# A change to a kernel

A Trainium2 kernel in raw Bass. Each change is traced through the code before it is run; then its result is given, and at the end why.

## The inputs

From the reference program:

~~~python
D_MODEL = 1024
BATCH = 1
SEQ = 256
DEPTH = 2
MEM_LEN = 256
CONV_CH = D_MODEL // 4
CONV_WIDTH = 31
CONV_PAD = (CONV_WIDTH - 1) // 2
DIFF_HEADS = 4
DIFF_W = D_MODEL // 2
DIFF_DV = DIFF_W // DIFF_HEADS
DIFF_DH = DIFF_DV // 2
DIFF_QK_W = DIFF_HEADS * 2 * DIFF_DH
MEM_HEADS = 4
MEM_W = D_MODEL // 4
MEM_DH = MEM_W // MEM_HEADS
MIX_W = CONV_CH + DIFF_W + MEM_W
IN_W = 2 * CONV_CH + 2 * DIFF_QK_W + DIFF_W + MEM_W
D_FF = 4 * D_MODEL
N_BUCKETS = 32
MAX_DISTANCE = 128
Q_BLOCK = 128
ALPHA = (2.0 * DEPTH) ** 0.25
BETA = (8.0 * DEPTH) ** -0.25
LN_EPS = 1e-5
DEPTH_2 = 1
CHUNK = 64
EPS = 1e-6
ATTN_HEADS = 16
HEAD_DIM = 64
Q_RANK = 256
KV_RANK = 128
IDX_HEADS = 16
IDX_DIM = 64
TOPK_MAX = 256
NUM_BUCKETS = 32
D_INNER = 2 * D_MODEL
SSD_HEADDIM = 64
SSD_HEADS = D_INNER // SSD_HEADDIM
SSD_GROUPS = 8
D_STATE = 128
CONV_W = 4
CONV_DIM = D_INNER + 2 * SSD_GROUPS * D_STATE
D_FF_2 = -(-8 * D_MODEL // (3 * 256)) * 256
IN_COLS = int(sum(IN_SIZES))
def setup_inputs(seed=0):
    out = dict(first_inputs(seed))
    for name, value in second_inputs(seed + 1).items():
        if name != "x":
            out[name + "_2"] = value
    return out
def setup_inputs(seed=0):
    import zlib
    import numpy as np
    out = dict(_drawn_inputs(seed))
    spreads = {}
    factors = {'conv_b': 7.12,
     'conv_ln_g': 8.0,
     'conv_ln_b': 8.0,
     'lambda_q1': 3.715,
     'lambda_k1': 3.048,
     'lambda_q2': 4.105,
     'lambda_k2': 4.213,
     'diff_norm_g': 8.0,
     'post_norm_mix_2': 3.797,
     'pre_norm_ffn_2': 2.833,
     'post_norm_ffn_2': 4.113,
     'q_norm_2': 5.859,
     'kv_norm_2': 8.0,
     'rel_bias_2': 4.253,
     'kidx_norm_2': 6.589,
     'conv_b_2': 8.0,
     'd_skip_2': 3.568,
     'ssd_norm_2': 4.002}
    for name, (base, spread) in spreads.items():
        noise = np.random.default_rng([zlib.crc32(name.encode()), seed]).standard_normal(out[name].shape)
        drawn = base * np.exp(spread * noise) if base else spread * noise
        out[name] = __import__('jax').numpy.asarray(drawn.astype(out[name].dtype))
    for name, factor in factors.items():
        out[name] = (out[name] * factor).astype(out[name].dtype)
    return out
~~~

## The kernel

This version passes the check below. Parts that the changes do not touch are left out, as marked.

~~~python
from contextlib import ExitStack
import numpy as np
import concourse.bass as bass
from concourse import mybir
ALU = mybir.AluOpType
ACT = mybir.ActivationFunctionType
F32 = mybir.dt.float32
I32 = mybir.dt.int32
X = mybir.AxisListType.X
P = 128
T = 256
TT = T // P
D = 1024
DC = D // P
DEPTH = 2
# ... lines 16 to 18 left out
PAD = TAPS // 2
# ... lines 20 to 23 left out
ACCS = 4
# ... lines 25 to 28 left out
LAYER_ACCS = 20
OUT_BANKS = (2, 3, 0, 1)
H, Q = T // 2, UCOLS // 2
UP_UNITS, DOWN_UNITS = FF // UCOLS, 2 * (FF // (UROWS * P))
FFN_UNITS = UP_UNITS + DOWN_UNITS
GROUPS = UP_UNITS + 2
STEPS = 12
DIFF_STEPS = 8
HEAD_ACCS = 12
# ... lines 38 to 68 left out
SSD_HEADS = 32
SSD_GROUPS = 8
# ... lines 71 to 75 left out
FIRST2 = 16 - (STEPS2 + 2) // 2
KEPT = 384
# ... lines 78 to 111 left out
ATTN_T = 4 * DEPTH * FFN_UNITS
TAIL_T = ATTN_T + 8
TAIL_G = DEPTH * GROUPS + 2
# ... lines 115 to 118 left out
    before = 16 * DEPTH * LAYER_UNITS // RING
# ... lines 120 to 122 left out
        self.engine, self.semaphore, self.n = engine, semaphore, 0
# ... lines 124 to 131 left out
def build(nc, a, out, stop=None):
    with ExitStack() as ctx:
        def sb(name, shape, dt=F32):
            return ctx.enter_context(nc.sbuf_tensor(name, shape, dt))
        def sem(name):
            return ctx.enter_context(nc.semaphore(name))
        ring = sb("ring", [P, RING, UROWS, UCOLS])
        ident = sb("ident", [P, P])
# ... lines 140 to 147 left out
        ysq = sb("ysq", [P, DC, T])
# ... lines 149 to 160 left out
        upad = sb("upad", [P, 2, T + 2 * PAD])
        cst = st
        rst = stw
        work = sb("work", [P, 14, T])
# ... lines 165 to 167 left out
        tri = sb("tri", [P, KEPT])
# ... lines 169 to 180 left out
        adm = sb("adm", [P, TT, T])
        per_head = sb("per_head", [P, 3, SSD_HEADS])
        expa = sb("expa", [P, SSD_HEADS])
# ... lines 184 to 190 left out
        pre = sb("pre", [P, 2, 2, T + TAPS2 - 1])
        top = sb("top", [P, TT, 8])
        dtv = sb("dtv", [P, TT, SSD_HEADS])
        dte = sb("dte", [P, TT, SSD_HEADS])
# ... lines 195 to 201 stand in the diff
        latsq = [big[:, 22:24, :], big[:, 24:26, :]]
        latr = [big[:, 26:28, :], big[:, 28:29, :]]
        isc, iwork = big[:, 12:14, :], big[:, 14:16, :]
        relu2 = work[:, 0:8, :].rearrange("p (a b) t -> p a b t", a=4)
        bias2 = hid[:, :, :].rearrange("p (t h) s -> p t h s", t=TT)
        xtok2 = hid[:, 0:16, :].rearrange("p a b -> p (a b)").rearrange("p (t d) -> p t d", t=TT)
# ... lines 208 to 211 left out
        dec = ysq[:, 0:6, :].rearrange("p a b -> p (a b)").rearrange("p (i l) -> p i l", i=4)
        mat = work[:, 0:12, :].rearrange("p a b -> p (a b)").rearrange("p (u i l) -> p u i l", u=2, i=4)
        ztmp = work[:, 0:4, :].rearrange("p (a b) t -> p a b t", a=2)
# ... lines 215 to 222 left out
        prow = ysq[:, 0:3, :].rearrange("p a (b c) -> p (a b) c", c=P)
# ... lines 224 to 229 left out
        mv = sb("mv", [P, TT, 2])
        rs0 = sb("rs0", [P, TT])
        xtok = hid[:, 0:8, :].rearrange("p a b -> p (a b)").rearrange("p (t d) -> p t d", t=TT)
        mtok = hid[:, 8:16, :].rearrange("p a b -> p (a b)").rearrange("p (t d) -> p t d", t=TT)
# ... lines 234 to 239 stand in the diff
        scr = [ctx.enter_context(nc.psum_tensor(f"scr{i}", [P, 2, T], F32)) for i in range(2)]
        ptb = ctx.enter_context(nc.psum_tensor("ptb", [P, 4, P], F32))
        pvw = ctx.enter_context(nc.psum_tensor("pvw", [P, 4, P], F32))
        pvb = pvw[:, 0:2, :]
        pv_z = pvw[:, :, :].rearrange("p (h a) b -> p h (a b)", h=2)
# ... lines 245 to 250 left out
        back_low, back_high = scr[0][:, :, :].rearrange("p a b -> p (a b)"), ptb[:, :, :].rearrange("p a b -> p (a b)")
# ... lines 252 to 272 left out
        attn_t = [flat12(t) for t in (hid[:, 0:12, :], hid[:, 16:28, :])]
        sattn = mid[:, 0:8, :].rearrange("p a b -> p (a b)").rearrange("p (i k t) -> p i k t", i=4, k=4)
# ... lines 275 to 292 left out
        mem_half_in, warm_ready, mem_full, mem_copied, coef_full, coef_ready = map(sem, (
            "mem_half_in", "warm_ready", "mem_full", "mem_copied", "coef_full", "coef_ready"))
        consts_in, x_in, mem_in, small_in, bias_out, bias_in = map(sem, (
# ... lines 296 to 298 left out
        filled = sem("filled")
        drained = sem("drained")
# ... lines 301 to 314 left out
        conv_done, cstat, csub, csq_ready, cnorm, cexp = map(sem, (
            "conv_done", "cstat", "csub", "csq_ready", "cnorm", "cexp"))
        y_ready, rstd_ready, yn_ready = map(sem, ("y_ready", "rstd_ready", "yn_ready"))
        out_ready, stored = sem("out_ready"), sem("stored")
        xb_ready, tok_full, mean_ready, tok_rstd, nmr_ready = map(sem, ("xb_ready", "tok_full", "mean_ready", "tok_rstd", "nmr_ready"))
        ytok_low, ytok_high, back_low_full, back_high_full, xlow_ready, xhigh_ready = map(sem, (
            "ytok_low", "ytok_high", "back_low_full", "back_high_full", "xlow_ready", "xhigh_ready"))
        rows_in, xaff_ready, mean2_ready, tok2_rstd, nmr2_ready = map(sem, (
            "rows_in", "xaff_ready", "mean2_ready", "tok2_rstd", "nmr2_ready"))
        ytok2_low, ytok2_high, back2_low_full, back2_high_full, x2low_ready, x2high_ready = map(sem, (
            "ytok2_low", "ytok2_high", "back2_low_full", "back2_high_full", "x2low_ready", "x2high_ready"))
        t_ready, t_free, sx_ready, sh_ready = map(sem, ("t_ready", "t_free", "sx_ready", "sh_ready"))
        ma_full, mb_full, mc_full, mz_full = map(sem, ("ma_full", "mb_full", "mc_full", "mz_full"))
        ma_free, mb_free, mc_free, mz_free = map(sem, ("ma_free", "mb_free", "mc_free", "mz_free"))
        c_step, relu_done = sem("c_step"), sem("relu_done")
        gains_ready, gains_out, gains_in = map(sem, ("gains_ready", "gains_out", "gains_in"))
        ssq_ready, ssum_ready, rdown_ready, ygain_ready = map(sem, (
            "ssq_ready", "ssum_ready", "rdown_ready", "ygain_ready"))
        gate_done, mix_step, ms_full, ms_ln = map(sem, ("gate_done", "mix_step", "ms_full", "ms_ln"))
        pos_in, consts2_in = sem("pos_in"), sem("consts2_in")
        xsq_ready, h2_ready, lat_sq, lat_rstd, lat_ready = map(sem, ("xsq_ready", "h2_ready", "lat_sq", "lat_rstd", "lat_ready"))
        blk_ready, step_ready = sem("blk_ready"), sem("step_ready")
# ... lines 337 to 344 stand in the diff
        zsum_ready, ada_scaled, sattn_ready = sem("zsum_ready"), sem("ada_scaled"), sem("sattn_ready")
        xn_low, xn_high, turn_full, h2_low, h2_high = map(sem, (
            "xn_low", "xn_high", "turn_full", "h2_low", "h2_high"))
        mixsq_ready, mixsum_ready, rmix_ready, xsqt_ready, xsum_ready, rx_ready = map(sem, (
# ... lines 349 to 355 left out
        def _(sp):
# ... lines 357 to 371 left out
            sp.dma_start(ident[:, :], a["k_ident"]).then_inc(ident_in, 16)
# ... lines 373 to 414 left out
        def _(pool):
# ... lines 416 to 423 left out
            for g in range(4):
                pool.dma_start(posk[32 * g:32 * g + 32, :], positions[:, 64 * g:64 * g + 64].broadcast_to([32, 64])).then_inc(pos_in, 16)
            pool.dma_start(posq, positions.broadcast_to([P, T])).then_inc(pos_in, 16)
            for t in range(TT):
                pool.dma_start(post[:, t:t + 1], positions[:, t * P:(t + 1) * P].rearrange("o p -> p o")).then_inc(pos_in, 16)
            pool.wait_ge(drained, ACCS + 3)
            pool.dma_start(strip_rows, offs).then_inc(bias_out, 16)
            pool.wait_ge(bias_out, 16)
            for h in range(4):
                pool.dma_start(strips[h * P * 2 * T:(h + 1) * P * 2 * T].rearrange("(p j) -> p j", p=P),
                               strip_rows[h:h + 1, :].broadcast_to([P, 2 * T])).then_inc(bias_out, 16)
# ... lines 435 to 440 left out
            for l in range(DEPTH):
# ... lines 442 to 456 left out
                for q in range(4):
# ... lines 458 to 466 left out
                    pool.tensor_tensor(a21, a11, a21, ALU.subtract).then_inc(sh_ready, 1)
                    pool.tensor_tensor(s2, s1, a11, ALU.subtract).then_inc(sh_ready, 1)
                    pool.wait_ge(sh_ready, base + 3)
                    pool.tensor_tensor(s4, a12, s2, ALU.subtract).then_inc(sh_ready, 1)
            def token_sums2(base, a11, a12, a21, a22, s1, s2, s3, s4):
                pool.tensor_tensor(s1, a21, a22, ALU.add).then_inc(sh_ready, 1)
                pool.wait_ge(sh_ready, base + 1)
                pool.tensor_tensor(s3, a11, a21, ALU.subtract).then_inc(sh_ready, 1)
                pool.tensor_tensor(s2, s1, a11, ALU.subtract).then_inc(sh_ready, 1)
                pool.wait_ge(sh_ready, base + 3)
                pool.tensor_tensor(s4, a12, s2, ALU.subtract).then_inc(sh_ready, 1)
            pool.wait_ge(gains_ready, 1)
# ... lines 479 to 486 stand in the diff
            pool.wait_ge(gains_out, 16 * 2 * DC)
            pool.wait_ge(mc_full, TAIL_G + G_Z + 4)
            for w in range(2):
                pool.dma_start(gain_rows[w], gain_store[w:w + 1, :].rearrange("o (h d) -> o h d", h=2).broadcast_to([P, 2, 512])).then_inc(gains_in, 16)
# ... lines 491 to 497 left out
        def _(act):
            steps = Steps(act, act_seq)
            act.sem_inc(drained, ACCS)
# ... lines 501 to 511 left out
            bank = [0]
            def full():
                act.wait_ge(filled, bank[0] + 1)
                bank[0] += 1
                return acc[(bank[0] - 1) % ACCS]
            act.preload_act_table_set("natural_log_exp_and_others")
            for j in (0, 2):
                b = full()
                act.activation(memT[:, 2 * j:2 * j + 2, :], b[:, :, :], ACT.Copy).then_inc(drained, 1)
            b = full()
            act.activation(offs, b[0:4, :, :].rearrange("p a b -> p (a b)"), ACT.Copy).then_inc(drained, 1)
            act.wait_ge(xnorm, 1)
            steps.link(act.activation(rs0[:, :], mv[:, :, 1], ACT.Ln, bias=LN_EPS))
            act.activation(rs0[:, :], rs0[:, :], ACT.Exp, scale=-0.5).then_inc(xnorm_exp, 1)
            act.wait_ge(zeroed, 2)
            for i in range(2):
# ... lines 528 to 530 left out
                ins.then_inc(drained, 1)
            b = full()
            act.activation(pcol[:, 0:2, 0:127], b[:, :, 0:127], ACT.Copy).then_inc(drained, 1)
            for i, n in ((2, 123), (3, 128), (4, 33)):
                b = full()
                act.activation(pcol[:, i, 0:n], b[:, 0, 0:n], ACT.Copy).then_inc(drained, 1)
            act.wait_ge(drained, ACCS + 7)
            for j in range(4):
                b = full()
                for i in range(2):
# ... lines 541 to 543 left out
                    ins.then_inc(drained if i else x_ready, 1)
            full()
            act.activation(vm, pv_z.rearrange("p h n -> p (h n)"), ACT.Copy).then_inc(drained, 1)
            act.activation(silc[:, 0, :], pcol[:, 2, 115:123], ACT.Exp, scale=-1.0).then_inc(silc_exp, 1)
# ... lines 548 to 556 left out
            def weights_back(i, n):
                act.wait_ge(t_full, l * STEPS + i + 1)
                act.activation(pt[:, i % 2, 0:n, :], ptb[:, 0:n, :], ACT.Copy).then_inc(pt_ready, 1)
# ... lines 560 to 578 left out
            for l in range(DEPTH):
                bank[0] = 0
                def full():
                    act.wait_ge(filled, l * LAYER_ACCS + HEAD_ACCS + bank[0] + 1)
                    bank[0] += 1
                    return acc[(bank[0] - 1) % ACCS]
# ... lines 585 to 656 left out
                for t in range(TT):
# ... lines 658 to 664 left out
                    for c in range(4):
                        act.activation(x[:, c, t * P:(t + 1) * P], back_low[:, c * P:(c + 1) * P], ACT.Identity,
                                       scale=pc[:, 32 + c:33 + c], bias=pc[:, 40 + c:41 + c]).then_inc(xlow_ready, 1)
# ... lines 668 to 703 left out
                for t in range(TT):
                    act.wait_ge(back2_low_full, TT * l + t + 1)
                    for c in range(4):
                        act.activation(x[:, c, t * P:(t + 1) * P], back2[t][0][:, c * P:(c + 1) * P], ACT.Identity,
                                       scale=pc[:, 48 + c:49 + c], bias=pc[:, 56 + c:57 + c]).then_inc(x2low_ready, 1)
# ... lines 709 to 712 left out
            def copied(dst, src, func=ACT.Copy, **more):
                act.activation(dst, src, func, **more).then_inc(drained, 1)
            def own_drain():
                act.wait_ge(drained, DONE + bank[0])
            def inverse_rms2(n, scale=1.0, eps=RMS_EPS):
                act.wait_ge(ms_full, n)
                act.activation(stw[:, 0, :], ms, ACT.Ln, scale=scale, bias=eps).then_inc(ms_ln, 1)
                act.wait_ge(ms_ln, n)
                act.activation(stw[:, 1, :], stw[:, 0, :], ACT.Exp, scale=-0.5).then_inc(rstd_ready, 1)
# ... lines 722 to 734 left out
            for j in range(4):
                act.activation(ysq[:, 2 * j:2 * j + 2, :], x[:, 2 * j:2 * j + 2, :], ACT.Square).then_inc(xsq_ready, 1)
# ... lines 737 to 752 left out
            for i in range(2):
# ... lines 754 to 757 left out
                act.activation(latr[i], latr[i], ACT.Exp, scale=-0.5).then_inc(lat_rstd, 1)
            for ci in range(EARLY_BIAS, 8):
                bias_back(ci)
                if ci == EARLY_BIAS:
                    act.wait_ge(turn_full, 4)
                    for n in range(4):
                        act.activation(xtok_h[:, n // 2, n % 2, :], early_banks[n], ACT.Copy).then_inc(xn_low, 1)
# ... lines 765 to 771 left out
            def index_relu(p):
                act.wait_ge(i_full, p + 1)
                for m in range(2):
# ... lines 775 to 777 left out
                    act.activation(relu2[:, n % 4], scr[m][:, :, :], ACT.Relu).then_inc(relu_ready, 1)
# ... lines 779 to 783 left out
            for j in range(8):
                copied(q2[:, 2 * j:2 * j + 2, :], full()[:, :, :])
                index_relu(j)
            def output_back2(i):
                act.wait_ge(o_full, DEPTH * STEPS + i + 1)
                t, j = i // 8, i % 8
                act.activation(q2[:, 2 * j:2 * j + 2, t * P:(t + 1) * P], pvb[:, :, :], ACT.Copy).then_inc(o_drained, 1)
# ... lines 791 to 794 left out
                    weights_back(k - 1, 4)
                if 0 <= k - 2 < STEPS2:
                    output_back2(k - 2)
            for b2 in range(16):
# ... lines 799 to 811 stand in the diff
            for u in range(2):
                k = u - 2
# ... lines 814 to 825 stand in the diff
                    act.wait_ge(d_ready, 2 * g + u + 1)
                    act.activation(dec[:, 2 * u:2 * u + 2, :], dec[:, 2 * u:2 * u + 2, :], ACT.Exp).then_inc(dexp_ready, 1)
            decays(0)
            for g in range(SSD_GROUPS):
                b = full()
                if g < 4:
                    copied(sgb[:, 2 * g:2 * g + 2, :], b[:, :, :], ACT.Tanh, scale=0.5)
                else:
# ... lines 834 to 836 left out
                    copied(gtmp[:, 2 * (j % 2):2 * (j % 2) + 2, :], b[:, :, :], ACT.Tanh, scale=0.5)
                if g + 1 < SSD_GROUPS:
                    decays(g + 1)
                copied(ys[:, 2 * g:2 * g + 2, :], full()[:, :, :])
            def first_bank2(k):
                act.wait_ge(ma_full, TAIL_G + k + 1)
                act.wait_ge(mz_free, TAIL_G + k + 1)
                act.activation(quads[:, 6:8, :], acc[2 * ((k + 1) % 2)][:, :, :], ACT.Copy).then_inc(ma_free, 1)
            def combined(k):
                act.wait_ge(mz_free, TAIL_G + k + 2)
# ... lines 847 to 864 left out
            def row_rstd(total, total_ready, out_ap, out_sem):
                act.wait_ge(total_ready, 1)
                steps.link(act.activation(out_ap, total, ACT.Ln, scale=1.0 / D, bias=RMS_EPS))
                act.activation(out_ap, out_ap, ACT.Exp, scale=-0.5).then_inc(out_sem, 1)
# ... lines 869 to 879 left out
            def tile_rstd(t, total, total_ready, out_ap, out_sem):
                act.wait_ge(total_ready, t + 1)
                steps.link(act.activation(out_ap[:, t:t + 1], total[:, t:t + 1], ACT.Ln, scale=1.0 / D, bias=RMS_EPS))
                act.activation(out_ap[:, t:t + 1], out_ap[:, t:t + 1], ACT.Exp, scale=-0.5).then_inc(out_sem, 1)
            for t in range(TT):
# ... lines 885 to 900 left out
                act.activation(xn[:, t, 0, :], otok_h[:, t, 0, :], ACT.Copy, scale=rx[:, t:t + 1]).then_inc(xn_low, 1)
# ... lines 902 to 920 left out
        def _(dve):
            steps = Steps(dve, dve_seq)
            tt, ts, stt = dve.tensor_tensor, dve.tensor_scalar, dve.scalar_tensor_tensor
# ... lines 924 to 1094 left out
            for l in range(DEPTH):
# ... lines 1096 to 1130 left out
                for k in range(STEPS + 1):
# ... lines 1132 to 1140 left out
                    if k == 4:
                        dve.wait_ge(drained, done + 11)
                        tt(cy, cy, over(cst[:, 0, :], 2), ALU.subtract).then_inc(csub, 1)
# ... lines 1144 to 1191 left out
            def bank_out(n):
                dve.wait_ge(drained, DONE + n)
# ... lines 1194 to 1219 left out
            bank_out(21)
            dtb = per_head[:, 0:1, :].broadcast_to([P, TT, SSD_HEADS])
            steps.link(tt(dtv[:, :, :], dtv[:, :, :], dtb, ALU.add))
            stt(dte[:, :, :], dtv[:, :, :], -1.0, dtv[:, :, :], ALU.mult, ALU.max).then_inc(dt_sum, 1)
            dve.wait_ge(dt_log, 1)
            steps.link(stt(dtp[:, :, :], dtv[:, :, :], 0.0, dte[:, :, :], ALU.max, ALU.add))
            dve.wait_ge(dt_exp, 1)
            stt(da[:, :, :], dtp[:, :, :], -1.0, expa[:, :].unsqueeze(1).broadcast_to([P, TT, SSD_HEADS]), ALU.mult, ALU.mult)\
# ... lines 1228 to 1234 stand in the diff
                        w = pcol[:, 3, 32 * tap + c:32 * tap + c + 1]
                        src = pre[:, b2 % 2, i, tap:tap + T]
                        if tap == 0:
                            ins = ts(xbc[:, c, :], src, w, pcol[:, 4, c:c + 1], ALU.mult, ALU.add)
# ... lines 1239 to 1241 left out
                        if tap == TAPS2 - 1 and i == 1:
                            ins.then_inc(pre_used, 1)
# ... lines 1244 to 1297 left out
            def combine2(k, c11, c12, c21, c22, flat=quads):
# ... lines 1299 to 1305 left out
                tt(flat[:, 2:4, :], flat[:, 1:2, :].broadcast_to([P, 2, T]), scr[s][:, :, :], ALU.add).then_inc(c_step, 1)
                dve.wait_ge(c_step, 2 * before + 1)
                tt(c22, flat[:, 2, :].rearrange("p (a t) -> p a t", t=H), scr[s][:, 1, :].rearrange("p (a t) -> p a t", t=H), ALU.add)\
                    .then_inc(mc_free, 1)
                tt(c12, flat[:, 3, :].rearrange("p (a t) -> p a t", t=H), flat[:, 7, :].rearrange("p (a t) -> p a t", t=H), ALU.add)\
                    .then_inc(c_step, 1)
            def combine2_last(k, c21, flat=quads):
                dve.wait_ge(mz_full, TAIL_G + k + 1)
                tt(c21, flat[:, 2, :].rearrange("p (a t) -> p a t", t=H), pv_z[:, 0, :].rearrange("p (a t) -> p a t", t=H), ALU.add)\
                    .then_inc(mz_free, 1)
            def attn_sums(u):
                n, t, base = ATTN_OUT + u, attn_t[u], ATTN_T + 4 * u
# ... lines 1318 to 1320 left out
                tt(t[:, 0], b12, b11, ALU.subtract).then_inc(t_ready, 1)
                tt(b12, b22, b12, ALU.subtract).then_inc(t_ready, 1)
                dve.wait_ge(t_ready, base + 1)
                tt(t[:, 1], b22, t[:, 0], ALU.subtract).then_inc(t_ready, 1)
                dve.wait_ge(t_ready, base + 3)
# ... lines 1326 to 1332 stand in the diff
            dve.wait_ge(sattn_ready, 1)
            tt(sattn[:, 1], sattn[:, 0], a11, ALU.subtract).then_inc(sattn_ready, 1)
            dve.wait_ge(sattn_ready, 3)
            tt(sattn[:, 3], a12, sattn[:, 1], ALU.subtract).then_inc(sattn_ready, 1)
            attn_sums(1)
            for u in range(2):
                k, c = u - 2, 4 * u
# ... lines 1340 to 1355 stand in the diff
                for u in range(2):
                    dve.wait_ge(dexp_ready, 2 * g + u + 1)
                    for m in range(2):
                        q = 2 * u + m
                        h = 4 * g + q
                        stt(mat[:, g % 2, q, 0:T], dec[:, q, 0:T], dtp[:, 0, h:h + 1], cbm[:, g % 2, 0:T], ALU.mult, ALU.mult)
                        ins = stt(mat[:, g % 2, q, T:KEPT], dec[:, q, T:KEPT], dtp[:, 1, h:h + 1], cbm[:, g % 2, T:KEPT],
                                  ALU.mult, ALU.mult)
                    ins.then_inc(m_ready, 1)
            differences(0)
            matrices(0)
            for g in range(SSD_GROUPS):
                if g + 1 < SSD_GROUPS:
                    dve.wait_ge(m_ready, 2 * g + 2)
# ... lines 1370 to 1384 left out
            dve.wait_ge(ys_ready, SSD_GROUPS)
            def unit_sums(m, t):
# ... lines 1387 to 1392 left out
                tt(t[:, 0, 0:kn], b12, b11, ALU.subtract).then_inc(t_ready, 1)
                tt(b12, b22, b12, ALU.subtract).then_inc(t_ready, 1)
                dve.wait_ge(t_ready, base + 1)
                tt(t[:, 1, 0:kn], b22, t[:, 0, 0:kn], ALU.subtract).then_inc(t_ready, 1)
                dve.wait_ge(t_ready, base + 3)
                tt(t[:, 2, 0:kn], b21, t[:, 1, 0:kn], ALU.subtract).then_inc(t_ready, 1)
# ... lines 1399 to 1402 left out
            def combine2_tokens(k, h, which):
# ... lines 1404 to 1411 left out
                tt(flat[:, 2:4, :], flat[:, 1:2, :].broadcast_to([P, 2, T]), scr[s][:, :, :], ALU.add).then_inc(c_step, 1)
                dve.wait_ge(c_step, 2 * before + 1)
                tt(ydown[:, 1, h, Q:], flat[:, 2, :], scr[s][:, 1, :], ALU.add).then_inc(mc_free, 1)
                tt(ydown[:, 0, h, Q:], flat[:, 3, :], flat[:, 7, :], ALU.add).then_inc(c_step, 1)
                dve.wait_ge(mz_full, before + 1)
                tt(ydown[:, 1, h, 0:Q], flat[:, 2, :], pv_z[:, 0, :], ALU.add).then_inc(mz_free, 1)
# ... lines 1418 to 1425 left out
            def gained(k):
                dve.wait_ge(zsq_ready, k + 1)
                for c in range(4 * k, 4 * k + 4):
                    ts(ys[:, c, :], ys[:, c, :], pcol[:, 2, 99 + c:100 + c], None, ALU.mult).then_inc(gy_ready, 1)
# ... lines 1430 to 1547 left out
        def _(pe):
            bank = [0]
            units_done = [0]
            to_release = [0]
            def mm(dst, w, m, start, stop, turned=False):
                ins = pe.matmul(dst, w, m, start=start, stop=stop, is_transpose=turned, skip_group_check=True)
                if to_release[0] and not stop:
                    to_release[0] -= 1
                    ins.then_inc(used, 1)
                return ins
# ... lines 1558 to 1678 left out
            def seven(w, t, t_base, group, s, z, z_first, z_wait, a11, a12, a22, s_of, s_sem, s_base, order, first, last,
                      written=(None, None), a22_ready=None, tokens=False):
                kn = a11.shape[1]
                for m in order:
                    if m == "m1":
                        if first:
                            pe.wait_ge(ma_free, group + 1)
                        product(w[:, 0:kn, 0:Q], a11, acc[2 * s][:, 0, :], first, last, written[0], tokens)
                    elif m == "m2":
                        if first:
                            pe.wait_ge(mb_free, group + 1)
                        product(w[:, kn:2 * kn, 0:Q], a12, acc[2 * s + 1][:, 0, :], first, last, written[1], tokens)
                    elif m == "m3":
                        pe.wait_ge(s_sem, s_base + 4)
                        ins = product(w[:, kn:2 * kn, Q:], s_of[3], acc[2 * s][:, 1, :], False, last, None, tokens)
                        if last:
                            ins.then_inc(ma_full, 1)
                    elif m == "m6":
                        pe.wait_ge(t_ready, t_base + 3)
                        pe.wait_ge(s_sem, s_base + 3)
                        ins = product(t[:, 1, 0:kn], s_of[1], acc[2 * s + 1][:, 1, :], False, last, None, tokens)
                        if last:
                            ins.then_inc(mb_full, 1)
                    elif m == "m5":
                        pe.wait_ge(t_ready, t_base + 1)
                        pe.wait_ge(s_sem, s_base + 1)
                        if first:
                            pe.wait_ge(mc_free, group + 1)
                        product(t[:, 0, 0:kn], s_of[0], scr[s][:, 1, :], first, last, None, tokens)
                    elif m == "m7":
                        pe.wait_ge(t_ready, t_base + 2)
                        pe.wait_ge(s_sem, s_base + 2)
                        ins = product(w[:, 0:kn, Q:], s_of[2], scr[s][:, 0, :], False, last, None, tokens)
                        if last:
                            ins.then_inc(mc_full, 1)
                    else:
                        pe.wait_ge(t_ready, t_base + 4)
                        if a22_ready is not None:
                            pe.wait_ge(a22_ready[0], a22_ready[1])
                        if z_wait:
                            pe.wait_ge(mz_free, group + 1)
                        ins = product(t[:, 2, 0:kn], a22, z, z_first, last, None, tokens)
                        ins.then_inc(mz_full if last else t_free, 1)
# ... lines 1722 to 1729 left out
            usual, opening = ("m1", "m3", "m2", "m6", "m5", "m7", "m4"), ("m1", "m2", "m4", "m5", "m7", "m6", "m3")
            for l in range(DEPTH):
# ... lines 1732 to 1734 left out
                def free_bank():
                    pe.wait_ge(drained, done + bank[0] + 1)
                    bank[0] += 1
                    return acc[(bank[0] - 1) % ACCS]
                def ready(n):
                    pe.wait_ge(drained, done + ACCS + n)
# ... lines 1741 to 1953 left out
            def bias_products(ci, tiles=range(TT)):
                pe.wait_ge(step_ready, ci + 1)
                for t in tiles:
                    bias_part(free_bank(), ci, t, range(8)).then_inc(filled, 1)
# ... lines 1958 to 1978 left out
            ins.then_inc(filled, 1)
# ... lines 1980 to 1987 left out
            mm(free_bank()[:, 0, :], ones[0:64, 2, :], latsq[1][0:64, 1, :], True, True).then_inc(filled, 1)
# ... lines 1989 to 1996 left out
            ins.then_inc(filled, 1)
            b = free_bank()
            mm(b[64:128, 0, :], ident[0:64, 0:64], kiz[0:64, 0, :], True, True).then_inc(filled, 1)
# ... lines 2000 to 2011 left out
            for n in (8, 16):
                w = next_unit().rearrange("p k n -> p (k n)")
                for j in range(0, n, 2):
# ... lines 2015 to 2019 left out
                    ins.then_inc(filled, 1)
# ... lines 2021 to 2023 left out
            def scores2(i):
                t, j = i // 8, i % 8
                pe.wait_ge(s_free, DEPTH * STEPS + i + 1)
                if i < 2:
                    pe.wait_ge(relu_ready, 16)
                for m in range(2):
                    ins = pe.matmul(scr[i % 2][:, m, :], q2[:, 2 * j + m, t * P:(t + 1) * P], kvn[:, :], start=True, stop=True)
                ins.then_inc(s_full, 1)
            def values2(i):
                pe.wait_ge(pt_ready, DEPTH * STEPS + i + 2)
                pe.wait_ge(o_drained, DEPTH * STEPS + i + 1)
                for kt in range(TT):
                    ins = pe.matmul(pvb[:, 0:2, :], kvtok[:, kt, :], pt[:, i % 2, kt:kt + 3:2, :], start=kt == 0, stop=kt == 1)
                ins.then_inc(o_full, 1)
# ... lines 2038 to 2049 stand in the diff
                            transposes(n - 1, 2)
                        if 0 <= n - 2 < STEPS2:
                            values2(n - 2)
                    c = 2 * (b2 % 2) + i
                    for k in range(DC):
                        ins = mm(b[:, i, :], w[:, k, c * P:(c + 1) * P], y[:, k, :], k == 0, k == DC - 1)
                    if i:
                        ins.then_inc(filled, 1)
                if b2 % 2:
                    to_release[0] += 1
            w = next_unit().rearrange("p k n -> p (k n)")
            pe.wait_ge(o_drained, DEPTH * STEPS + STEPS2 + 1)
            for j in range(4):
                b = free_bank()
# ... lines 2064 to 2117 stand in the diff
                    w = next_unit()
                features(w, [2 * (g % 2), 2 * (g % 2) + 1], y)
                if g % 2:
                    to_release[0] += 1
                if g + 1 < SSD_GROUPS:
                    decay_products(g + 1)
                pe.wait_ge(m_ready, 2 * g + 2)
                if g == 0:
                    ready(66)
                b = free_bank()
                for q in range(0, 4, 2):
                    halves = [(slice(64 * i, 64 * i + 64), q + i, 4 * g + q + i) for i in range(2)]
                    for half, i, h in halves:
                        mm(b[half, q // 2, :], xtok2[:, 0, 64 * h:64 * h + 64], mat[:, g % 2, i, 0:T], True, False)
                    for half, i, h in halves:
                        ins = mm(b[half, q // 2, P:T], xtok2[:, 1, 64 * h:64 * h + 64], mat[:, g % 2, i, T:KEPT], False, True)
                ins.then_inc(filled, 1)
            def tail_unit(m, t, a11, a12, a22, s_of, s_sem, s_base, order, written=(None, None), a22_ready=None, tokens=False):
                n, k, kn, first, last = TAIL[m]
                assert units_done[0] == n
                w = next_unit()
                seven(w, t, TAIL_T + 4 * m, TAIL_G + k, (k + 1) % 2, pv_z[:, 0, :], first, first, a11, a12, a22, s_of, s_sem, s_base, order,
# ... lines 2140 to 2146 stand in the diff
                    ready(82)
                tail_unit(m, tail_t[m % 2], y[:, 0:4, 0:H], y[:, 4:8, 0:H], y[:, 4:8, H:T], sz, sh_ready, 32, usual)
            for h in range(2):
                for q in range(2):
                    m, c = 4 + 2 * h + q, 8 * q
                    pe.wait_ge(gy_ready, c + 8)
                    tail_unit(m, tail_t[m % 2], ys[:, c:c + 4, 0:H], ys[:, c + 4:c + 8, 0:H], ys[:, c + 4:c + 8, H:T],
                              [sys_[q][:, 0], sys_[q][:, 1], ys[:, c:c + 4, H:T], sys_[q][:, 2]], sh_ready, 36 + 4 * q, usual)
# ... lines 2155 to 2157 left out
            def mixed_tokens(t, h):
                for k in range(DC):
                    ins = mm(mix_banks[t][h], mix2[:, k, t * P:(t + 1) * P], w_mix[h][:, k, :], k == 0, k == DC - 1)
# ... lines 2161 to 2209 left out
def constants():
# ... lines 2211 to 2226 left out
    b2 = (r2 > 0) * half + np.where(n < exact, n, np.minimum(large, half - 1))
# ... lines 2228 to 2237 left out
    tri = np.concatenate([query >= key, query[:, :P] >= key], 1).astype(np.float32)
    group = np.arange(P)[:, None, None] // 32 == np.arange(4)[None, :, None]
    return {"k_tri": tri, "k_lo": np.tile(lo, 4)[:, None].copy(), "k_diff": np.tile(diff, (1, 4)),
# ... lines 2241 to 2254 left out
~~~

## The check

Each version is built for the chip and then run in the instruction-level simulator with its race detector on. The run must end, and the outputs must be finite and agree with the reference within bounds. A version can fail by a data race, a semaphore race, a deadlock, NaN or inf, wrong values, a read of memory that it has not written, or a refusal by the build. The simulator fills memory that was never written with NaN and refuses most reads of bytes that still belong to an earlier tile. The race detector takes semaphore waits and drains, with what follows from them, as order. Queue order serves between TensorE's matmuls and transposes, except in the row-tile case below; on another engine it does not order a compute instruction's write after an earlier compute instruction's read, whatever the distance. It also counts as data races, when nothing orders them, two engines on one PSUM bank and 32-partition quadrant, reads included; two matmuls from different row tiles of one tiling mode into one bank and quadrant; and two Pool instructions in which different Q7 cores both read or both write the same 16 partitions, the cores being counted from each operand's start partition. A wait on an engine's compute instruction covers its earlier compute instructions. Most reads of SBUF or PSUM bytes last written under another tensor's name are refused, padding included.

## Change 1, to the kernel above

~~~diff
--- before.py
+++ after.py
@@ -195,7 +195,8 @@
         dtp = sb("dtp", [P, TT, SSD_HEADS])
         da = sb("da", [P, TT, SSD_HEADS])
         acum = sb("acum", [P, TT, SSD_HEADS])
-        acumT = work[0:2 * SSD_HEADS, 13, :]
+        acumT = work[0:SSD_HEADS, 13, :]
+        acum_rows = [[pre[:, 0, :, 0:T], pre[:, 1, :, 0:T]], [adm[:, :, :], upad[:, :, 0:T]]]
         xbc = big
         steps_of = [big[:, 0:8, :], big[:, 8:16, :], mid[:, 12:20, :]]
         ql, kvki, qn = big[:, 16:18, :], big[:, 18:20, :], big[:, 20:22, :]
@@ -234,6 +235,7 @@
         offs = hid[0:4, 16:18, :].rearrange("p a b -> p (a b)")
         blank = upad[:, :, :].rearrange("p a b -> p (a b)")
         strips = nc.dram_tensor("strips", (4 * P * 2 * T + T,), F32).ap()
+        acum_store = nc.dram_tensor("acum_store", (SSD_HEADS, T), F32).ap()
         gain_store = nc.dram_tensor("gain_store", (2, D), F32).ap()
         strip_rows = nc.dram_tensor("strip_rows", (4, 2 * T), F32).ap()
         acc = [ctx.enter_context(nc.psum_tensor(f"acc{i}", [P, 2, T], F32)) for i in range(ACCS)]
@@ -337,8 +339,9 @@
         i_full, relu_ready, relu_used = map(sem, ("i_full", "relu_ready", "relu_used"))
         pre_used, silu_done = sem("pre_used"), sem("silu_done")
         dt_sum, dt_exp, dt_log, da_ready = map(sem, ("dt_sum", "dt_exp", "dt_log", "da_ready"))
-        cb_full, cb_free, ab_full, d_ready, dexp_ready, m_ready = map(sem, (
-            "cb_full", "cb_free", "ab_full", "d_ready", "dexp_ready", "m_ready"))
+        acum_in = [[sem(f"acum_in{i}{u}") for u in range(2)] for i in range(2)]
+        cb_full, cb_free, acum_out, d_ready, dexp_ready, m_ready = map(sem, (
+            "cb_full", "cb_free", "acum_out", "d_ready", "dexp_ready", "m_ready"))
         gate_used, ys_ready, zy_ready, zsq_ready, gy_ready, mix2_ready = map(sem, (
             "gate_used", "ys_ready", "zy_ready", "zsq_ready", "gy_ready", "mix2_ready"))
         xres_ready, hf_ready = sem("xres_ready"), sem("hf_ready")
@@ -479,8 +482,24 @@
             for w in range(2):
                 for c in range(DC):
                     pool.dma_start(gain_store[w:w + 1, c * P:(c + 1) * P].rearrange("o p -> p o"), mcol[:, 2 + w, c:c + 1]).then_inc(gains_out, 16)
+            def acum_row_pair(g, u):
+                if g >= 2:
+                    pool.wait_ge(d_ready, 2 * (g - 2) + u + 1)
+                h = 4 * g + 2 * u
+                pool.dma_start(acum_rows[g % 2][u], acum_store[h:h + 2, :].rearrange("(o m) t -> o m t", o=1).broadcast_to([P, 2, T]))\
+                    .then_inc(acum_in[g % 2][u], 16)
+            pool.wait_ge(drained, HEAD_ACCS + ACCS + DEPTH * LAYER_ACCS + 56)
+            pool.dma_start(acum_store, acumT).then_inc(acum_out, 16)
+            pool.wait_ge(acum_out, 16)
+            pool.wait_ge(pre_used, 16)
+            for g in range(2):
+                for u in range(2):
+                    acum_row_pair(g, u)
             pool.wait_ge(cb_full, 1)
             token_sums2(32, y[:, 0:4, 0:H], y[:, 4:8, 0:H], y[:, 0:4, H:T], y[:, 4:8, H:T], *sz)
+            for g in range(2, SSD_GROUPS):
+                for u in range(2):
+                    acum_row_pair(g, u)
             pool.wait_ge(gy_ready, 8)
             token_sums2(36, ys[:, 0:4, 0:H], ys[:, 4:8, 0:H], ys[:, 0:4, H:T], ys[:, 4:8, H:T],
                         sys_[0][:, 0], sys_[0][:, 1], ys[:, 0:4, H:T], sys_[0][:, 2])
@@ -799,13 +818,15 @@
                 if b2 >= FIRST2:
                     slot2(2 * (b2 - FIRST2))
                     slot2(2 * (b2 - FIRST2) + 1)
+                if b2 == 15:
+                    copied(acum[:, :, :], full()[:, :, 0:SSD_HEADS])
                 b = full()
                 if b2 >= 2:
                     act.wait_ge(pre_used, b2 - 1)
                 copied(pre[:, b2 % 2, :, TAPS2 - 1:], b[:, :, :])
             for j in range(4):
-                act.activation(ysq[:, 2 * j:2 * j + 2, :], full()[:, :, :], ACT.Copy, scale=0.5).then_inc(drained, 3 if j == 3 else 1)
-            bank[0] += 2
+                act.activation(ysq[:, 2 * j:2 * j + 2, :], full()[:, :, :], ACT.Copy, scale=0.5).then_inc(drained, 1)
+            copied(acumT, full()[0:SSD_HEADS, 0, :])
             for q in range(4):
                 act.wait_ge(pre_used, 4 * (q + 1))
                 act.activation(xbc[:, 8 * q:8 * q + 8, :], xbc[:, 8 * q:8 * q + 8, :], ACT.Silu).then_inc(silu_done, 1)
@@ -814,12 +835,11 @@
                 act.wait_ge(ma_full, TAIL_G + k + 1)
                 act.wait_ge(mz_free, TAIL_G + k + 1)
                 act.activation(attn_quads[:, 6:8, :], acc[2 * ((k + 1) % 2)][:, :, :], ACT.Copy).then_inc(ma_free, 1)
-            copied(acum[:, :, :], full()[:, :, 0:SSD_HEADS])
             for t in range(TT):
-                if t:
-                    copied(acumT, full()[0:2 * SSD_HEADS, 0, :])
                 for j in range(4):
-                    copied(xtok2[:, t, 512 * j:512 * j + 512], full()[:, :, :].rearrange("p a b -> p (a b)"))
+                    act.activation(xtok2[:, t, 512 * j:512 * j + 512], full()[:, :, :].rearrange("p a b -> p (a b)"), ACT.Copy)\
+                       .then_inc(drained, 3 if t and j == 3 else 1)
+            bank[0] += 2
             act.preload_act_table_set("exp_and_others")
             def decays(g):
                 for u in range(2):
@@ -1228,7 +1248,7 @@
                 .then_inc(da_ready, 1)
             def conv2(b2, taps=range(TAPS2)):
                 if taps[0] == 0:
-                    bank_out(35 + b2)
+                    bank_out(35 + b2 + (b2 == 15))
                 for tap in taps:
                     for i in range(2):
                         c = 2 * b2 + i
@@ -1326,7 +1346,7 @@
                 tt(t[:, 2], b21, t[:, 1], ALU.subtract).then_inc(t_ready, 1)
             attn_sums(0)
             conv2(15)
-            bank_out(56)
+            bank_out(55)
             a11, a12, a21, a22 = ysq[:, 0:4, 0:H], ysq[:, 4:8, 0:H], ysq[:, 0:4, H:T], ysq[:, 4:8, H:T]
             tt(sattn[:, 0], a21, a22, ALU.add).then_inc(sattn_ready, 1)
             tt(sattn[:, 2], a11, a21, ALU.subtract).then_inc(sattn_ready, 1)
@@ -1340,16 +1360,17 @@
                 dve.wait_ge(mz_free, TAIL_G + k + 1)
                 combine2(k, ya[:, c:c + 2, 0:H], ya[:, c + 2:c + 4, 0:H], ya[:, c:c + 2, H:T], ya[:, c + 2:c + 4, H:T], attn_quads)
                 combine2_last(k, ya[:, c:c + 2, H:T], attn_quads)
-            bank_out(57)
+            bank_out(50)
             def differences(g):
                 dve.wait_ge(cb_full, g + 1)
                 tt(cbm[:, g % 2, :], ptb[:, :, :].rearrange("p a b -> p (a b)")[:, 0:KEPT], tri[:, :], ALU.mult).then_inc(cb_free, 1)
                 for u in range(2):
-                    dve.wait_ge(ab_full, 2 * g + u + 1)
+                    rows = acum_rows[g % 2][u]
+                    dve.wait_ge(acum_in[g % 2][u], 16 * (g // 2 + 1))
                     for m in range(2):
                         h = 4 * g + 2 * u + m
-                        ts(dec[:, 2 * u + m, 0:T], scr[u][:, m, :], acum[:, 0, h:h + 1], 0.0, ALU.subtract, ALU.min)
-                        ins = ts(dec[:, 2 * u + m, T:KEPT], scr[u][:, m, P:T], acum[:, 1, h:h + 1], 0.0, ALU.subtract, ALU.min)
+                        ts(dec[:, 2 * u + m, 0:T], rows[:, m, :], acum[:, 0, h:h + 1], 0.0, ALU.subtract, ALU.min)
+                        ins = ts(dec[:, 2 * u + m, T:KEPT], rows[:, m, P:T], acum[:, 1, h:h + 1], 0.0, ALU.subtract, ALU.min)
                     ins.then_inc(d_ready, 1)
             def matrices(g):
                 dve.wait_ge(cb_free, g + 1)
@@ -2038,12 +2059,18 @@
             for b2 in range(16):
                 if b2 % 2 == 0:
                     w = next_unit()
+                if b2 == 15:
+                    pe.wait_ge(da_ready, 1)
+                    b = free_bank()
+                    mm(b[:, 0, 0:SSD_HEADS], tri[:, 0:P], da[:, 0, :], True, True)
+                    mm(b[:, 1, 0:SSD_HEADS], tri[:, P:T], da[:, 0, :], True, False)
+                    mm(b[:, 1, 0:SSD_HEADS], tri[:, 0:P], da[:, 1, :], False, True).then_inc(filled, 1)
                 b = free_bank()
                 for i in range(2):
+                    if b2 == FIRST2 - 1 and i:
+                        scores2(0)
                     if b2 >= FIRST2:
                         n = 2 * (b2 - FIRST2) + i
-                        if n == 0:
-                            scores2(0)
                         if n + 1 < STEPS2:
                             scores2(n + 1)
                         if 0 <= n - 1 < STEPS2:
@@ -2064,54 +2091,39 @@
                 for h in range(4 * j, 4 * j + 4):
                     half = 64 * (h % 2)
                     ins = mm(b[half:half + 64, h // 2 % 2, :], w[:, 64 * h:64 * h + 64], q2[:, h, :], True, True)
-                ins.then_inc(filled, 3 if j == 3 else 1)
-            bank[0] += 2
+                ins.then_inc(filled, 1)
             to_release[0] += 1
-            ready(56)
+            ready(50)
+            b = free_bank()
+            for i in range(TT):
+                ins = mm(b[0:SSD_HEADS, 0, i * P:(i + 1) * P], acum[:, i, :], ident[:, :], True, True)
+            ins.then_inc(filled, 1)
+            ready(55)
             for u in range(2):
                 w = next_unit()
                 k = u - 2
-                seven(w, attn_t[u], ATTN_T + 4 * u, TAIL_G + k, (k + 1) % 2, pv_z[:, 0, :], True, True, ysq[:, 0:4, 0:H], ysq[:, 4:8, 0:H],
-                      ysq[:, 4:8, H:T], [sattn[:, i] for i in range(4)], sattn_ready, 0, usual if u else opening, True, True)
+                for order in ((usual,) if u else (("m1",), opening[1:])):
+                    seven(w, attn_t[u], ATTN_T + 4 * u, TAIL_G + k, (k + 1) % 2, pv_z[:, 0, :], True, True, ysq[:, 0:4, 0:H], ysq[:, 4:8, 0:H],
+                          ysq[:, 4:8, H:T], [sattn[:, i] for i in range(4)], sattn_ready, 0, order, True, True)
+                    ready(56)
                 to_release[0] += 1
-            pe.wait_ge(da_ready, 1)
             pe.wait_ge(ma_free, TAIL_G + 2)
             pe.wait_ge(mb_free, TAIL_G + 2)
-            b = free_bank()
-            mm(b[:, 0, 0:SSD_HEADS], tri[:, 0:P], da[:, 0, :], True, True)
-            mm(b[:, 1, 0:SSD_HEADS], tri[:, P:T], da[:, 0, :], True, False)
-            mm(b[:, 1, 0:SSD_HEADS], tri[:, 0:P], da[:, 1, :], False, True).then_inc(filled, 1)
             pe.wait_ge(silu_done, 4)
             for t in range(TT):
-                if t:
-                    ready(57)
-                    b = free_bank()
-                    for rows in (slice(0, SSD_HEADS), slice(SSD_HEADS, 2 * SSD_HEADS)):
-                        for i in range(TT):
-                            ins = mm(b[rows, 0, i * P:(i + 1) * P], acum[:, i, :], ident[:, :], True, True)
-                    ins.then_inc(filled, 1)
                 for j in range(4):
                     b = free_bank()
                     flat = b[:, :, :].rearrange("p a b -> p (a b)")
                     for i in range(4):
                         ins = pe.transpose(flat[:, i * P:(i + 1) * P], xbc[:, 4 * j + i, t * P:(t + 1) * P], ident[:, :])
-                    ins.then_inc(filled, 1)
+                    ins.then_inc(filled, 3 if t and j == 3 else 1)
+            bank[0] += 2
             def decay_products(g):
                 if g >= 1:
                     pe.wait_ge(cb_free, g)
                 flat = ptb[:, :, :].rearrange("p a b -> p (a b)")
                 mm(flat[:, 0:T], xbc[:, 16 + g, 0:P], xbc[:, 24 + g, :], True, True)
                 mm(flat[:, T:KEPT], xbc[:, 16 + g, P:T], xbc[:, 24 + g, P:T], True, True).then_inc(cb_full, 1)
-                if g >= 1:
-                    pe.wait_ge(d_ready, 2 * g)
-                for m in range(2):
-                    for u in range(2):
-                        rows, h = slice(SSD_HEADS * u, SSD_HEADS * (u + 1)), 4 * g + 2 * u + m
-                        one = ident[rows, SSD_HEADS * u + h:SSD_HEADS * u + h + 1].broadcast_to([SSD_HEADS, P])
-                        ins = mm(scr[u][:, m, :], one, acumT[rows], True, True)
-                ins.then_inc(ab_full, 2)
-            ready(62)
-            pe.wait_ge(mc_free, TAIL_G + 2)
             decay_products(0)
             for g in range(SSD_GROUPS):
                 if g % 2 == 0:
@@ -2140,7 +2152,6 @@
                       first, last, written, a22_ready, tokens)
                 to_release[0] += 1
             pe.wait_ge(cb_free, SSD_GROUPS)
-            pe.wait_ge(d_ready, 2 * SSD_GROUPS)
             ready(81)
             for m in range(4):
                 if m == 1:
~~~

### Trace

1. Hunks in order.
 - `acumT` becomes `work[0:32, 13, :]`. `acum_rows` names four [128, 2, 256] SBUF views: two of `pre`, then `adm` and `upad`.
 - A DRAM tensor `acum_store` (32, 256) is added.
 - Semaphores: `ab_full` goes, `acum_out` and four `acum_in` come.
 - Pool stores `acumT`, then loads broadcast row pairs.
 - ACT copies `acum` at `b2 == 15`, copies `acumT` after the projections, and moves the +3 jump on `drained` to the last `xtok2` copy.
 - DVE: `conv2(15)` waits one bank later, `bank_out` values become 55 and 50, and `differences` reads SBUF rows.
 - PE: the cumulative sum moves into `b2 == 15`, `scores2(0)` moves to `b2 == 6`, the first `seven` is split, and the row-broadcast matmuls go with their waits.
 - The last PE hunk drops `d_ready, 16` before the tail.

2. Bank count. `bank_out(35 + b2)` makes b2=0 copy 35 and b2=14 copy 49. Now `acum` is 50, b2=15 is 51, the projections are 52 to 55, `acumT` is 56. `35 + b2 + (b2 == 15)` gives 51, `bank_out(55)` covers `ysq`, `bank_out(50)` covers `acum`. The eight `xtok2` copies are 57 to 64, the last raising `drained` by 3 to 66. Both PE and ACT add 2 to `bank[0]`, and PE raises `filled` by 3. `ready(66)` then means all of `xtok2`. ACT and PE order match: slots, `acum`, b on ACT; `acum`, b on PE.

3. Do the skipped numbers free a bank early? Bank 67 is `acc[66 % 4]` = `acc[2]`, last used by copy 63, and its `free_bank` needs 63 copies. Bank 68 is `acc[3]`, used by copy 64, and needs a count of 64, reached only by the jump. Both hold.

4. First `seven`, k = -2, s = 1: m1 writes `acc[2]`, m2 `acc[3]`. Copy 55 used index 54, `acc[2]`; `acumT` used index 55, `acc[3]`. PE does `ready(55)`, runs `("m1",)`, then `ready(56)`, then `opening[1:]`, whose first member is m2. Each bank is drained before it is rewritten, and ACT reading `acc[3]` beside m1 is a different bank. `True, True` still fill `first, last`. For copy 57, `acc[0]` was used by u=1; `ma_free` and `mb_free` at `TAIL_G + 2` stay in place.

5. Can `b2 == 15` deadlock? Its second `free_bank` (51) needs copy 47, b2=12, which needs `pre_used` 11. ACT does that copy before `slot2(12)`, conv2(10) does not hang on later ACT slots, and no scores remain at n = 16 or 17. PE's `transposes(15)`, `values2(14)` and `values2(15)` need nothing of the `acum` copy, so ACT's slots before it are served. `da_ready`: `da` precedes the `conv2` calls in DVE code, and `free_bank` for b2 of 6 and up already depends on `pre_used` 1. Closed.

6. `scores2(0)` at b2=6, i=1 writes `scr[0]`. Is it still being read? `if i < 2: pe.wait_ge(relu_ready, 16)` covers all sixteen ACT relus reading `scr`, and the `q2` copies, each before its relu. Its `s_free` wait travels with it. With `STEPS2` 16, `FIRST2` is 7, so b2=7 starts with `scores2(1)` and no step is skipped.

7. `used`: after u=1 one release is pending. Formerly the `True, False` tri matmul spent it; now the first non-stop matmul of `features` does, after one `next_unit`. The ring must hold two units there; at the first attention unit it already held three (b2=15's, the projection's, that one), because projection matmuls all have stop set. No starvation. At `b2 == 15` nothing is pending, since b2=14 released it.

8. `acumT` matmuls: lhsT `acum[:, i, :]` has 32 columns, output partitions 0 to 31, stationary and moving both 128 rows; legal. PE waits `ready(50)` for `acum`. ACT writes `work[0:32, 13]` after the attention outputs reached it through PE, so softmax users of `work` are behind it. `mat` covers blocks 0 to 11, not 13.

9. Pool's store: `drained` at ACCS + ... + 56 matches PE's `done + ACCS + 56`, the `acumT` copy. Then `acum_out` 16 before any load. The Trainium skill's DMA page says two DMAs on one queue are not ordered and only the full increment means the data landed; that wait supplies it. Source is `acum_store[h:h+2]` with h = 4g + 2u, broadcast over 128 partitions, fp32 to fp32, matching h = 4g + 2u + m on DVE.

10. Overwriting `pre`, `adm`, `upad`. Conv reads of `pre` end with increment 16 of `pre_used`; Pool waits for it. That wait covers all earlier DVE work, and the 56th drain covers earlier ACT work and PE through `acumT`. So earlier readers of `adm` and `upad` on these engines are ordered. Whether a left-out view of these buffers lives on into the tail is not visible. DVE reads each under its own name.

11. Reuse. Pair (2, 0) waits `d_ready` 1, pair (2, 1) waits 2, pair (7, 1) waits 2*5+1+1 = 12, which is `differences(5)`, u=1. DVE waits 16, 32, 48, 64 on one semaphore per slot, and a new load starts only after the former was consumed. Two loads in flight cannot share a count.

12. Cycle through Pool? Rows for g = 0, 1 are issued before `cb_full, 1`; `token_sums2(32)` waits only for its own steps; rows 2 to 7 need `d_ready` of two groups back. `gy_ready` comes after. Pool needs `gains_ready` first; its producer is left out, so an early increment cannot be confirmed on the page.

13. Removed waits. `dec` lies in `ysq`, read by both `seven` units; `differences(0)` waits `cb_full` 1, set by a PE matmul after them. PE no longer writes `scr` in decays, so the `mc_free` and `d_ready` waits go with it; the tail still waits `mc_free` inside m5. `ptb` is guarded by `cb_free`, and its older ACT reads by `pt_ready`. `dec` reuse stays behind `m_ready` and `dexp_ready`. The new `ts` operands are SBUF, all from partition 0. Four more semaphores cannot be totalled.

14. Weighing: no fault is found. The riskiest access is the Pool load into `adm`, `upad` and `pre`, closed by `pool.wait_ge(pre_used, 16)` after the drain wait of 56 and on reuse by `d_ready`. Residual doubt lies in the left-out `gains_ready` and any unseen aliases. The forecast is a pass.

Verdict before the run: it passes the check (chance of passing: 84 in 100).

### Result

The version passed the check. It also gave the right result on a Trainium2 chip.

## Why change 1 passed

A near version failed with a semaphore race:

~~~text
SemaphoreRace: DVE (I-3915) waits for semaphore $227 acum_in >= 16, which can be met by Pool (I-468) (incremented it to 16) and also by Pool (I-471) (incremented it to 64): on hardware the wait may pass after either.
~~~

From that version to this one:

~~~diff
--- before.py
+++ after.py
@@ -340,6 +340,7 @@
         pre_used, silu_done = sem("pre_used"), sem("silu_done")
         dt_sum, dt_exp, dt_log, da_ready = map(sem, ("dt_sum", "dt_exp", "dt_log", "da_ready"))
-        cb_full, cb_free, acum_out, acum_in, d_ready, dexp_ready, m_ready = map(sem, (
-            "cb_full", "cb_free", "acum_out", "acum_in", "d_ready", "dexp_ready", "m_ready"))
+        acum_in = [[sem(f"acum_in{i}{u}") for u in range(2)] for i in range(2)]
+        cb_full, cb_free, acum_out, d_ready, dexp_ready, m_ready = map(sem, (
+            "cb_full", "cb_free", "acum_out", "d_ready", "dexp_ready", "m_ready"))
         gate_used, ys_ready, zy_ready, zsq_ready, gy_ready, mix2_ready = map(sem, (
             "gate_used", "ys_ready", "zy_ready", "zsq_ready", "gy_ready", "mix2_ready"))
@@ -487,5 +488,5 @@
                 h = 4 * g + 2 * u
                 pool.dma_start(acum_rows[g % 2][u], acum_store[h:h + 2, :].rearrange("(o m) t -> o m t", o=1).broadcast_to([P, 2, T]))\
-                    .then_inc(acum_in, 16)
+                    .then_inc(acum_in[g % 2][u], 16)
             pool.wait_ge(drained, HEAD_ACCS + ACCS + DEPTH * LAYER_ACCS + 56)
             pool.dma_start(acum_store, acumT).then_inc(acum_out, 16)
@@ -1366,5 +1367,5 @@
                 for u in range(2):
                     rows = acum_rows[g % 2][u]
-                    dve.wait_ge(acum_in, 16 * (2 * g + u + 1))
+                    dve.wait_ge(acum_in[g % 2][u], 16 * (g // 2 + 1))
                     for m in range(2):
                         h = 4 * g + 2 * u + m
~~~

The most fragile place is the four row loads that Pool issues back to back. `for g in range(2):` starts all of them without waiting for DVE to consume any, and DVE needs each pair by itself.

This version gives every buffer its own counter, `.then_inc(acum_in[g % 2][u], 16)`, and DVE waits for `16 * (g // 2 + 1)`: 16, 32, 48, 64 over the four uses of a slot. A slot is refilled only after `pool.wait_ge(d_ready, 2 * (g - 2) + u + 1)`, so DVE's wait on the previous load and its reads come first. No two loads in flight feed one counter.

The near version used one `acum_in` with `16 * (2 * g + u + 1)`. Its four loads took the counter to 64, and the message says the wait for 16 could be met by I-468 or by I-471. I-468 is likely the first load and I-471 the fourth. The deciding rule comes from the message, and the DMA page of the Trainium skill agrees: each DMA adds its 16 piecemeal, so loads sharing a counter can satisfy an early threshold before the first has landed.

The store and loads through `acum_store` are ordered separately by `pool.wait_ge(acum_out, 16)`.

The trace in hindsight. The forecast was right. Step 11 decided it: its "Two loads in flight cannot share a count" is exactly what separates this version from the near one, although step 14 ranked the load's overwrite of `pre`, `adm` and `upad` as the riskier access. Recounted: copies 50, 51, 52 to 55, 56, then 57 to 64 with the jump to 66; the (7, 1) load waits for `d_ready` 12. Step 12 left the producer of `gains_ready` open, step 10 possible later views of the buffers, and step 13 the semaphore total; the pass settles all three. Steps 5 and 6 rested on `STEPS2` being 16, a left-out line.

To carry over. When a change prefetches several DMA loads that are waited for one at a time, check that each in-flight buffer has its own semaphore, and that a buffer's next load waits for an increment made after its previous load was waited for and read.
